# A change to a kernel

A Trainium2 kernel in Tile for eight cores. Each change is traced through the code before it is run; then its result is given, and at the end why.

## The inputs

From the reference program:

~~~python
D_MODEL = 1024
BATCH = 1
SEQ = 1024
DEPTH = 1
DN_HEADS = 8
DN_DK = 128
DN_DV = 128
DN_CONV = 4
DN_CHUNK = 64
DIL_GROUPS = ((128, 1), (512, 4), (2048, 16))
DIL_HEADS = 4
DIL_DH = 128
ATT_BLOCK = 128
NORM_EPS = 1e-6
N_DIL = len(DIL_GROUPS)
DN_QK_W = DN_HEADS * DN_DK
DN_V_W = DN_HEADS * DN_DV
DIL_W = DIL_HEADS * DIL_DH
PROJ_SIZES = (DN_QK_W, DN_QK_W, DN_V_W, DN_V_W, DN_HEADS, DN_HEADS,
              N_DIL * DIL_W, N_DIL * DIL_W, N_DIL * DIL_W, DIL_W, D_MODEL, D_MODEL)
PROJ_W = sum(PROJ_SIZES)
kernel_name = "hybrid_deltanet_dilated_alibi_block"
_drawn_inputs = setup_float32
def setup_float32(seed: int = 0) -> dict:
    key = jax.random.key(0)
    ks = jax.random.split(key, 12)
    f32 = jnp.float32
    x = jax.random.normal(ks[0], (BATCH, SEQ, D_MODEL), f32)
    norm_w = 1.0 + 0.01 * jax.random.normal(ks[1], (DEPTH, D_MODEL), f32)
    w_in = jax.random.normal(ks[2], (DEPTH, D_MODEL, PROJ_W), f32) * D_MODEL ** -0.5
    conv_w = jax.random.normal(ks[3], (DEPTH, DN_CONV, 2 * DN_QK_W + DN_V_W), f32) * DN_CONV ** -0.5
    a_log = jnp.log(jax.random.uniform(ks[4], (DEPTH, DN_HEADS), f32, 1.0, 16.0))
    dt = jnp.exp(jax.random.uniform(ks[5], (DEPTH, DN_HEADS), f32, np.log(1e-3), np.log(1e-1)))
    dt_bias = dt + jnp.log(-jnp.expm1(-dt))
    dn_norm_w = 1.0 + 0.01 * jax.random.normal(ks[6], (DEPTH, DN_DV), f32)
    w_o_dn = jax.random.normal(ks[7], (DEPTH, DN_V_W, D_MODEL), f32) * DN_V_W ** -0.5
    w_o_dil = jax.random.normal(ks[8], (DEPTH, DIL_W, D_MODEL), f32) * DIL_W ** -0.5
    w_out = jax.random.normal(ks[9], (DEPTH, D_MODEL, D_MODEL), f32) * D_MODEL ** -0.5
    final_norm_w = 1.0 + 0.01 * jax.random.normal(ks[10], (D_MODEL,), f32)
    return {"x": x, "norm_w": norm_w, "w_in": w_in, "conv_w": conv_w, "a_log": a_log,
            "dt_bias": dt_bias, "dn_norm_w": dn_norm_w, "w_o_dn": w_o_dn, "w_o_dil": w_o_dil,
            "w_out": w_out, "final_norm_w": final_norm_w}
def setup_float32(seed=0):
    import zlib
    import numpy as np
    out = dict(_drawn_inputs(seed))
    spreads = {}
    factors = {'norm_w': 8.0, 'dn_norm_w': 8.0, 'final_norm_w': 5.84}
    for name, (base, spread) in spreads.items():
        noise = np.random.default_rng([zlib.crc32(name.encode()), seed]).standard_normal(out[name].shape)
        drawn = base * np.exp(spread * noise) if base else spread * noise
        out[name] = __import__('jax').numpy.asarray(drawn.astype(out[name].dtype))
    for name, factor in factors.items():
        out[name] = (out[name] * factor).astype(out[name].dtype)
    return out
def setup_inputs():
    return {k: jnp.asarray(v).astype(jnp.bfloat16) for k, v in setup_float32(0).items()}
~~~

## The kernel

This version passes the check below. Parts that the changes do not touch are left out, as marked.

~~~python
import numpy as np
import concourse.bass as bass
from concourse import mybir
BF = mybir.dt.bfloat16
F32 = mybir.dt.float32
F16 = mybir.dt.float16
ACTF = mybir.ActivationFunctionType
ALU = mybir.AluOpType
AX = mybir.AxisListType
EPS = 1e-6
C_QA, C_KA, C_VA, C_ZA, C_BA = 0, 1024, 2048, 3072, 4096
C_QB, C_KB, C_VB, C_ZB, C_GA, C_GB = 4112, 5648, 7184, 8720, 9232, 10256
LEVELS = (2, 4, 8, 16, 32, 64)
def input_shard_spec():
    return {}
def _tables():
    import ml_dtypes
    bf = ml_dtypes.bfloat16
    t = np.arange(128)
    ident = np.eye(128, dtype=np.float32)
    minc = (t[:, None] <= t[None, :]).astype(np.float32)
    msx = (t[:, None] > t[None, :]).astype(np.float32)
    tok = np.array([4 * l + c for c in range(4) for l in range(32)])
    perm = np.zeros((128, 128), np.float32)
    perm[tok, t] = 1.0
    sq = np.concatenate([perm, ident, minc[tok], msx[tok], 1e30 * msx], axis=1).astype(bf)
    sqf = np.concatenate([minc[tok], perm.T], axis=1).astype(np.float32)
# ... lines 28 to 32 left out
    for b, m in zip(LEVELS, lv[1:]):
        odd = np.arange(128).reshape(-1, 2, b)[:, 1].reshape(-1)
        cols.append(np.tile(m.T[:, odd], (1, 4)))
    masks = np.concatenate(cols, axis=1).astype(np.uint16)
    BIG = 1e30
    L = np.arange(128)
# ... lines 39 to 47 left out
    def g1(lq, lk):
        d = lq[:, None] - lk[None, :]
        return np.where((d >= 0) & (d <= 128), d, BIG)
    def g2(lq, lk):
        d = lq[:, None] - lk[None, :]
        ok = (d >= 0) & (d % 4 == 0) & (d // 4 <= 128)
        return np.where(ok, d // 4, BIG)
# ... lines 55 to 59 left out
    for p in range(8):
        for g in range(3):
            slopes[p, :, g] = -sl[g * 4 + p // 2] * dil[g]
    return sq, sqf, masks, d0.astype(bf), d12.astype(bf), slopes
def kernel(tc, ins, outs):
    nc = tc.nc
    x, w_in = ins["x"][0], ins["w_in"][0]
    out = outs[0][0]
    sq_np, sqf_np, mk_np, d0_np, d12_np, slopes_np = _tables()
    sq_d = nc.inline_tensor(sq_np, "c_sq")
    sqf_d = nc.inline_tensor(sqf_np, "c_sqf")
    mk_d = nc.inline_tensor(mk_np, "c_mk")
    d0_d = nc.inline_tensor(d0_np, "c_d0")
    d12_d = nc.inline_tensor(d12_np, "c_d12")
    sl_d = nc.inline_tensor(slopes_np, "c_sl")
    pid = nc.partition_id()
    hd = nc.snap(pid // 2)
    par = nc.snap(pid % 2)
    NL = 1 + len(LEVELS)
    import contextlib
    es = contextlib.ExitStack()
    with es:
        const = es.enter_context(tc.sbuf_pool(name="const", bufs=1))
        big = es.enter_context(tc.sbuf_pool(name="big", bufs=1))
# ... lines 84 to 88 left out
        def PA(shape, dt=F32):
            return psA.tile(shape, dt, name="pa", tag="pa")
        def PB(shape, dt=F32):
            return psB.tile(shape, dt, name="pb", tag="pb")
        def PC(shape, dt=F32):
            return psC.tile(shape, dt, name="pc", tag="pc")
        xs = big.tile([128, 8, 1024], BF, name="xs", tag="xs")
        sq = const.tile([128, 640], BF, name="sq")
        sqf = const.tile([128, 256], F32, name="sqf")
        mk = const.tile([128, 128 + (NL - 1) * 256], mybir.dt.uint16, name="mk")
        nw8 = const.tile([8, 128], BF, name="nw8")
        def load_x(n):
            nc.sync.dma_start(out=xs[:, n, :], in_=x[n * 128:(n + 1) * 128, :])
        def load_cols(t, col):
            nc.sync.dma_start(out=t, in_=w_in.rearrange("(k p) c -> p k c", p=128)[:, :, col])
        dnww = big.tile([128, 4, 8, 128], BF, name="dnww", tag="dnw")
        wk_a, wv_a, wq_a, wz_a = (dnww[:, i] for i in range(4))
        wba = const.tile([128, 8, 16], BF, name="wba")
        cw = const.tile([128, 3, 4], BF, name="cw")
        hp = const.tile([128, 2], BF, name="hp")
        dnw = const.tile([128, 1], BF, name="dnw_")
        warm = const.tile([128, 1], F32, name="warm")
# ... lines 111 to 113 left out
        load_x(1)
        nc.sync.dma_start(out=sq[:, 0:256], in_=sq_d[:, 0:256])
        load_x(2)
        nc.sync.dma_start(out=nw8[:], in_=ins["norm_w"][0].rearrange("(k p) -> k p", p=128))
        for n in range(3, 8):
            load_x(n)
        load_cols(wk_a, bass.ds(C_KA + pid * 128, 128))
        load_cols(wba[:], slice(C_BA, C_BA + 16))
        nc.sync.dma_start(out=sq[:, 256:640], in_=sq_d[:, 256:640])
        for i in (1, 2, 0):
            nc.sync.dma_start(out=cw[:, i, :], in_=ins["conv_w"][0].rearrange("j c -> c j")[bass.ds(pid * 128 + i * 1024, 128), :])
        nc.sync.dma_start(out=sqf[:], in_=sqf_d[:, :])
        nc.sync.dma_start(out=hp[:, 0:1], in_=ins["a_log"][0:1, bass.ds(pid, 1)].to_broadcast([128, 1]))
        nc.sync.dma_start(out=hp[:, 1:2], in_=ins["dt_bias"][0:1, bass.ds(pid, 1)].to_broadcast([128, 1]))
        load_cols(wv_a, bass.ds(C_VA + pid * 128, 128))
        nc.sync.dma_start(out=mk[:], in_=mk_d[:, :])
        attw = big.tile([128, 10, 8, 128], BF, name="attw", tag="attw")
        for g in range(3):
            load_cols(attw[:, 3 + g], bass.ds(C_KB + g * 512 + hd * 128, 128))
            load_cols(attw[:, g], bass.ds(C_QB + g * 512 + hd * 128, 128))
        load_cols(wq_a, bass.ds(C_QA + pid * 128, 128))
        for g in range(3):
            load_cols(attw[:, 6 + g], bass.ds(C_VB + g * 512 + hd * 128, 128))
        load_cols(attw[:, 9], bass.ds(C_ZB + hd * 128, 128))
        load_cols(wz_a, bass.ds(C_ZA + pid * 128, 128))
        nc.sync.dma_start(out=dnw[:], in_=ins["dn_norm_w"].rearrange("o c -> c o"))
        wqb, wkb, wvb, wzb = [attw[:, i] for i in range(3)], [attw[:, 3 + i] for i in range(3)], [attw[:, 6 + i] for i in range(3)], attw[:, 9]
        d0 = const.tile([128, 2, 1152], BF, name="d0")
        for a in range(2):
            nc.sync.dma_start(out=d0[:, a, :], in_=d0_d[bass.ds(par, 1), a].rearrange("o p f -> (o p) f"))
        d12 = const.tile([128, 768], BF, name="d12")
        nc.sync.dma_start(out=d12[:], in_=d12_d[:, :])
        slope = const.tile([128, 3], F32, name="slope")
        nc.sync.dma_start(out=slope[:], in_=sl_d[bass.ds(pid, 1)].rearrange("o p f -> (o p) f"))
        wg = [big.tile([128, 8, 1024], BF, name="wga", tag="xs"), big.tile([128, 8, 1024], BF, name="wgb", tag="wgb")]
        for i in range(2):
            for k in range(0, 8, 4):
                nc.sync.dma_start(out=wg[i][:, k:k + 4, :], in_=w_in[k * 128:(k + 4) * 128, C_GA + i * 1024:C_GA + i * 1024 + 1024].rearrange("(k p) c -> p k c", p=128))
        xo = big.tile([128, 1024], BF, name="xo")
        nc.sync.dma_start(out=xo[:], in_=x[bass.ds(pid * 128, 128), :])
        fnw = const.tile([128, 1024], BF, name="fnw")
        nc.sync.dma_start(out=fnw[:], in_=ins["final_norm_w"][:].unsqueeze(0).to_broadcast([128, 1024]))
        perm, ident, minc, msx, negm = (sq[:, i * 128:(i + 1) * 128] for i in range(5))
        negm = negm.unsqueeze(1).to_broadcast([128, 4, 128])
        mincf, permTf = sqf[:, 0:128], sqf[:, 128:256]
        lvm = [mk[:, 0:128].unsqueeze(1).to_broadcast([128, 4, 128])] + [mk[:, 128 + i * 256:384 + i * 256] for i in range(NL - 1)]
        mh = const.tile([128, 16], F32, name="mh")
        nc.gpsimd.memset(mh[:], -0.5)
        wpow = const.tile([128, 1], F32, name="wpow")
        nc.gpsimd.memset(wpow[:], 1.0)
        nc.gpsimd.tensor_tensor(out=wpow[:], in0=wpow[:], in1=mh[:, 0:1], op=ALU.pow)
        ones = const.tile([128, 128], BF, name="ones")
        nc.gpsimd.memset(ones[:], 1.0)
        onesf = const.tile([128, 128], F32, name="onesf")
        nc.gpsimd.memset(onesf[:], 1.0)
        id16 = const.tile([128, 128], F16, name="id16")
        nc.gpsimd.tensor_copy(out=id16[:], in_=ident)
        identb = ident.unsqueeze(1).to_broadcast([128, 4, 128])
        Tb = [big.tile([128, 4, 128], BF, name=f"Tb{hf}") for hf in range(2)]
        Qb = [[big.tile([128, 4, 128], BF, name=f"Qb{hf}_{i}") for i in range(NL - 1)] for hf in range(2)]
        def after(inst, prev):
            tc.add_manual_dep(inst.ins, prev.ins.name, mybir.DependencyInfo(mybir.DependencyClass.NoSync, mybir.DependencyReason.DATA), reason="order")
            return inst
        def rsqrt(dst, src, n):
            return nc.gpsimd.tensor_tensor(out=dst, in0=src, in1=mh[:, 0:n], op=ALU.pow)
        hT = big.tile([128, 8, 1024], F16, name="hT", tag="hT")
        nwf = const.tile([128, 8], F32, name="nwf")
        wz = const.tile([128, 512], BF, name="wz")
        nc.vector.memset(wz[:], 0.0)
        junkA = wk.tile([128, 1024], BF, name="junkA", tag="t2k")
        junkD = wk.tile([128, 1024], BF, name="junkD", tag="t2k")
        ss = const.tile([128, 8], F32, name="ss")
        rs = const.tile([128, 8], F32, name="rs")
        dgn = big.tile([128, 8, 128], F16, name="dgn", tag="NN")
        def square(n):
            if n in (1, 3, 5):
                nc.vector.scalar_tensor_tensor(out=junkD[:], in0=xs[:, n, :], scalar=1.0, in1=xs[:, n, :], op0=ALU.mult, op1=ALU.mult, accum_out=ss[:, n:n + 1])
            else:
                nc.scalar.activation(junkA[:], xs[:, n, :], ACTF.Square, accum_out=ss[:, n:n + 1])
        def rstd(qr):
            sl = slice(2 * qr, 2 * qr + 2)
            nc.gpsimd.tensor_scalar(out=rs[:, sl], in0=ss[:, sl], scalar1=1024 * EPS, scalar2=None, op0=ALU.add)
            rsqrt(rs[:, sl], rs[:, sl], 2)
            n = 2 * qr
            nc.gpsimd.tensor_scalar(out=dgn[:, n, :], in0=perm, scalar1=rs[:, n:n + 1], scalar2=None, op0=ALU.mult)
        def diag(n):
            nc.vector.tensor_scalar(out=dgn[:, n, :], in0=perm, scalar1=rs[:, n:n + 1], scalar2=None, op0=ALU.mult)
        def turn(qr, j):
            pt = (PB if j % 2 == 0 else PC)([128, 2, 2, 128])
            for k2 in range(2):
                for n in range(2):
                    nc.tensor.matmul(pt[:, k2, n, :], xs[:, 2 * qr + n, (2 * j + k2) * 128:(2 * j + k2 + 1) * 128], dgn[:, 2 * qr + n, :], start=True, stop=True)
            return qr, j, pt
        def evac(qr, j, pt):
            if j % 2:
                for k2 in range(2):
                    k = 2 * j + k2
                    nc.scalar.activation(hT[:, k, qr * 256:(qr + 1) * 256], pt[:, k2].rearrange("p n c -> p (n c)"), ACTF.Copy, scale=nwf[:, k:k + 1])
            else:
                nc.vector.tensor_tensor(out=hT[:, 2 * j:2 * j + 2, qr * 256:(qr + 1) * 256], in0=pt[:].rearrange("p k n c -> p k (n c)"),
                                        in1=nwf[:, 2 * j:2 * j + 2].unsqueeze(2).to_broadcast([128, 2, 256]), op=ALU.mult)
        def idle(n, cols=512):
            for i in range(n):
                nc.tensor.matmul(pw[:, 0:cols], wz[:, 0:128], wz[:, 0:cols], start=True, stop=True)
        wbas = const.tile([128, 8, 2], BF, name="wbas")
        hpf = const.tile([128, 2], F32, name="hpf")
        ea = const.tile([128, 1], F32, name="ea")
        def proj(w, name):
            u = wk.tile([128, 1032], BF, name="u", tag="u")
            nc.gpsimd.memset(u[:, 0:8], 0.0)
            for hf in range(2):
                p = PA([128, 512])
                for k in range(8):
                    nc.tensor.matmul(p[:], w[:, k, :], hT[:, k, hf * 512:(hf + 1) * 512], start=(k == 0), stop=(k == 7))
                nc.scalar.copy(u[:, 8 + hf * 512:520 + hf * 512].rearrange("p (n l c) -> p n l c", n=4, c=4), p[:].rearrange("p (n c l) -> p n l c", n=4, c=4))
            return u
        def conv(u, idx, name):
            s = big.tile([128, 1024], BF, name=f"s_{name}")
            for hf in range(2):
                p = PA([128, 512])
                for i in range(4):
                    o = 5 + i + hf * 512
                    nc.tensor.matmul(p[:], dg[:, idx * 4 + i, :], u[:, o:o + 512], start=(i == 0), stop=(i == 3))
                th = wk.tile([128, 512], BF, name="th")
                nc.scalar.activation(th[:], p[:], ACTF.Tanh)
                nc.vector.scalar_tensor_tensor(out=s[:, hf * 512:(hf + 1) * 512], in0=th[:], scalar=1.0, in1=p[:], op0=ALU.add, op1=ALU.mult)
            return s
        def sumsq(s):
            s2 = wk.tile([128, 1024], BF, name="s2", tag="hx")
            p = PB([128, 8])
            for n in range(8):
                if n % 4 == 0:
                    nc.scalar.activation(s2[:, n * 128:n * 128 + 512], s[:, n * 128:n * 128 + 512], ACTF.Square)
                nc.tensor.matmul(p[:, n:n + 1], s2[:, n * 128:(n + 1) * 128], ones[:, 0:1], start=True, stop=True)
            return p
        def uview(u, hf):
            return u[:, 8 + hf * 512:520 + hf * 512].rearrange("p (n l c) -> p n l c", n=4, c=4)
        def cview(p):
            return p[:].rearrange("p (n c l) -> p n l c", n=4, c=4)
        uk = wk.tile([128, 1032], BF, name="u", tag="u")
        uv = wk.tile([128, 1032], BF, name="u", tag="u")
        kT = big.tile([128, 1024], BF, name="s_k")
        def kconv(hf):
            p = PA([128, 512])
            for i in range(4):
                o = 5 + i + hf * 512
                nc.tensor.matmul(p[:], dg[:, 4 + i, :], uk[:, o:o + 512], start=(i == 0), stop=(i == 3))
            return p, wk.tile([128, 512], BF, name="th")
        def ktanh(c):
            nc.scalar.activation(c[1][:], c[0][:], ACTF.Tanh)
        def ksilu(hf, p, th):
            nc.vector.scalar_tensor_tensor(out=kT[:, hf * 512:(hf + 1) * 512], in0=th[:], scalar=1.0, in1=p[:], op0=ALU.add, op1=ALU.mult)
        bap = const.tile([128, 8], F32, name="bap")
        beta = const.tile([128, 8], F32, name="beta")
        sp = const.tile([128, 8], F32, name="sp")
        nea = const.tile([128, 1], F32, name="nea")
        spb = sp[:].unsqueeze(2).to_broadcast([128, 8, 128])
        msg = big.tile([128, 8, 128], BF, name="msg")
        gam = big.tile([128, 8, 128], BF, name="gam")
        s2 = wk.tile([128, 1024], BF, name="s2", tag="hx")
        ssk = const.tile([128, 8], F32, name="ssk")
        cc_ = const.tile([128, 8], F32, name="cc_")
        NN = big.tile([128, 8, 128], BF, name="NN")
        cwf = const.tile([128, 3, 4], F32, name="cwf")
        dg = const.tile([128, 12, 128], BF, name="dg")
        U = [None, None]
        fills = Tb + Qb[0] + Qb[1]
        def fill(n):
            for t_ in fills[:n]:
                nc.vector.tensor_copy(out=t_[:], in_=identb)
            del fills[:n]
        def gamma_mm(hf):
            sl = slice(hf * 4, hf * 4 + 4)
            p = PB([128, 4, 128])
            nc.tensor.matmul(p[:], minc, msg[:, sl, :], start=True, stop=True)
            return p
        def kscale(hf):
            sl = slice(hf * 4, hf * 4 + 4)
            p = PC([128, 4])
            for n in range(4):
                nc.tensor.matmul(p[:, n:n + 1], s2[:, hf * 512 + n * 128:hf * 512 + (n + 1) * 128], ones[:, 0:1], start=True, stop=True)
            nc.vector.tensor_scalar(out=ssk[:, sl], in0=p[:], scalar1=EPS, scalar2=None, op0=ALU.add)
            rk2 = sm.tile([128, 4], F32, name="rk2")
            nc.vector.reciprocal(rk2[:], ssk[:, sl])
            nc.vector.scalar_tensor_tensor(out=cc_[:, sl], in0=rk2[:], scalar=-1.0, in1=beta[:, sl], op0=ALU.mult, op1=ALU.mult)
        def kk(hf):
            p = PC([128, 4, 128])
            for c in range(4):
                ts = slice((hf * 4 + c) * 128, (hf * 4 + c + 1) * 128)
                nc.tensor.matmul(p[:, c, :], kT[:, ts], kT[:, ts], start=True, stop=True)
            return p
        def tbase(hf, p):
            for c in range(4):
                n = hf * 4 + c
                nc.vector.scalar_tensor_tensor(out=NN[:, n, :], in0=p[:, c, :], scalar=cc_[:, n:n + 1], in1=gam[:, n, :], op0=ALU.mult, op1=ALU.mult)
            nc.vector.copy_predicated(out=Tb[hf][:], mask=lvm[0], data=NN[:, hf * 4:hf * 4 + 4, :])
        def ubase(hf):
            p = PB([128, 4, 128], BF)
            for c in range(4):
                nc.tensor.transpose(p[:, c, :], Tb[hf][:, c, :], ident)
            u = big.tile([128, 4, 128], BF, name=f"U{hf}")
            nc.scalar.copy(u[:], p[:])
            U[hf] = u
        def half(ap, b, par_):
            return ap.rearrange("p c (k e b) -> p (c k) e b", e=2, b=b)[:, :, par_, :]
        def halfc(ap, c, b, par_):
            return ap[:, c, :].rearrange("p (k e b) -> p k e b", e=2, b=b)[:, :, par_, :]
        def level(i, hf, part):
            b = LEVELS[i - 1]
            t, u, q_ = Tb[hf], U[hf], Qb[hf][i - 1]
            sh = dict(k=64 // b, b=b)
            if part == 0:
                p = PB([128, 256])
                for c in range(4):
                    nc.tensor.matmul(p[:, c * 64:(c + 1) * 64].rearrange("p (k b) -> p k b", **sh), NN[:, hf * 4 + c, :], halfc(u, c, b, 1), start=True, stop=True)
                nc.vector.copy_predicated(out=half(q_[:], b, 1), mask=lvm[i].rearrange("p (k b) -> p k b", b=b), data=p[:].rearrange("p (k b) -> p k b", b=b))
                return
            p = PB([128, 256])
            for c in range(4):
                nc.tensor.matmul(p[:, c * 64:(c + 1) * 64].rearrange("p (k b) -> p k b", **sh), t[:, c, :], halfc(q_, c, b, 1), start=True, stop=True)
            nc.scalar.copy(half(u[:], b, 1), p[:].rearrange("p (k b) -> p k b", b=b))
            if i < NL - 1:
                p = PB([128, 256])
                for c in range(4):
                    nc.tensor.matmul(p[:, c * 64:(c + 1) * 64].rearrange("p (k b) -> p k b", **sh), q_[:, c, :], halfc(t, c, b, 0), start=True, stop=True)
                if hf:
                    nc.vector.tensor_copy(out=half(t[:], b, 0), in_=p[:].rearrange("p (k b) -> p k b", b=b))
                else:
                    nc.scalar.copy(half(t[:], b, 0), p[:].rearrange("p (k b) -> p k b", b=b))
        def vproj(p, hf, ks):
            for k in ks:
                nc.tensor.matmul(p[:], wv_a[:, k, :], hT[:, k, hf * 512:(hf + 1) * 512], start=(k == 0), stop=(k == 7))
        ET = mybir.EngineType
        with tc.manual_schedule(engines={ET.PE, ET.Activation, ET.DVE, ET.Pool}):
            pw = psA.tile([128, 512], F32, name="pw", tag="pa")
# ... lines 349 to 354 left out
            pn = PB([128, 8])
            nc.tensor.matmul(pn[:], nw8[:], ident[0:8, 0:8], start=True, stop=True)
            nc.vector.tensor_scalar(out=nwf[:], in0=pn[:], scalar1=32.0, scalar2=None, op0=ALU.mult)
            diag(1)
            square(3)
            rstd(1)
            square(4)
            pt = []
            for j in range(4):
                pt.append(turn(0, j))
                idle(1, 256)
            evac(*pt[1])
            evac(*pt[3])
            evac(*pt[0])
            diag(3)
            square(6)
# ... lines 371 to 373 left out
            rstd(3)
            nc.gpsimd.memset(uk[:, 0:8], 0.0)
            nc.gpsimd.memset(uv[:, 0:8], 0.0)
            nc.gpsimd.tensor_scalar(out=cwf[:], in0=cw[:], scalar1=0.5, scalar2=None, op0=ALU.mult)
            for i in (4, 5, 6, 7):
                nc.gpsimd.tensor_scalar(out=dg[:, i, :], in0=ident, scalar1=cwf[:, i // 4, i % 4:i % 4 + 1], scalar2=None, op0=ALU.mult)
            evac(*pt[2])
            pt = []
            for j in range(4):
                pt.append(turn(1, j))
                idle(1, 512)
            evac(*pt[0])
            diag(5)
            evac(*pt[2])
            evac(*pt[1])
            evac(*pt[3])
            diag(7)
            nc.vector.tensor_copy(out=wbas[:], in_=wba[:].rearrange("p k (s h) -> p k s h", s=2)[:, :, :, bass.ds(pid, 1)].rearrange("p k s o -> p k (s o)"))
            pk0 = PA([128, 512])
            for j in range(4):
                evac(*turn(2, j))
                for k in (2 * j, 2 * j + 1):
                    nc.tensor.matmul(pk0[:], wk_a[:, k, :], hT[:, k, 0:512], start=(k == 0), stop=(k == 7))
            pba = PC([128, 8, 2])
            def ba(n):
                for k in range(8):
                    nc.tensor.matmul(pba[:, n, :], hT[:, k, n * 128:(n + 1) * 128], wbas[:, k, :], start=(k == 0), stop=(k == 7))
            for j in range(4):
                evac(*turn(3, j))
                ba(j)
            nc.scalar.copy(uview(uk, 0), cview(pk0))
            nc.vector.tensor_copy(out=hpf[:], in_=hp[:])
            c0 = kconv(0)
            for n in range(4, 8):
                ba(n)
            nc.scalar.activation(sp[:], pba[:, :, 1], ACTF.Softplus, bias=hpf[:, 1:2])
            nc.vector.tensor_copy(out=bap[:], in_=pba[:, :, 0])
            nc.scalar.activation(ea[:], hpf[:, 0:1], ACTF.Exp)
            nc.vector.tensor_scalar(out=nea[:], in0=ea[:], scalar1=-1.0, scalar2=None, op0=ALU.mult)
            pk1 = PA([128, 512])
            for k in range(8):
                nc.tensor.matmul(pk1[:], wk_a[:, k, :], hT[:, k, 512:1024], start=(k == 0), stop=(k == 7))
                if k == 3:
                    pbe = PB([128, 8])
                    nc.tensor.matmul(pbe[:], permTf, bap[:], start=True, stop=True)
            for hf in range(2):
                nc.vector.tensor_tensor(out=msg[:, hf * 4:hf * 4 + 4, :], in0=msx.unsqueeze(1).to_broadcast([128, 4, 128]), in1=spb[:, hf * 4:hf * 4 + 4, :], op=ALU.mult)
            g0 = gamma_mm(0)
            ktanh(c0)
            ksilu(0, *c0)
            fill(2)
            nc.scalar.activation(beta[:], pbe[:], ACTF.Tanh, scale=0.5)
            nc.vector.tensor_scalar(out=beta[:], in0=beta[:], scalar1=0.5, scalar2=0.5, op0=ALU.mult, op1=ALU.add)
            nc.scalar.activation(gam[:, 0:4, :], g0[:], ACTF.Exp, scale=nea[:])
            nc.scalar.activation(s2[:, 0:512], kT[:, 0:512], ACTF.Square)
            nc.scalar.copy(uview(uk, 1), cview(pk1))
            g1 = gamma_mm(1)
            kk0 = kk(0)
            kscale(0)
            c1 = kconv(1)
            ktanh(c1)
            tbase(0, kk0)
            nc.scalar.activation(gam[:, 4:8, :], g1[:], ACTF.Exp, scale=nea[:])
            pv0 = PA([128, 512])
            vproj(pv0, 0, range(0, 4))
            ubase(0)
            ksilu(1, *c1)
            fill(6)
            nc.scalar.activation(s2[:, 512:1024], kT[:, 512:1024], ACTF.Square)
            vproj(pv0, 0, range(4, 8))
            kk1 = kk(1)
            kscale(1)
            level(1, 0, 0)
            fill(6)
            tbase(1, kk1)
            nc.scalar.copy(uview(uv, 0), cview(pv0))
            pv1 = PA([128, 512])
            vproj(pv1, 1, range(0, 4))
            level(1, 0, 1)
            ubase(1)
            vproj(pv1, 1, range(4, 8))
            nc.scalar.copy(uview(uv, 1), cview(pv1))
        for i in range(1, NL):
            for hf in range(2):
                if i > 1 or hf:
                    level(i, hf, 0)
                    level(i, hf, 1)
        for i in (8, 9, 10, 11, 0, 1, 2, 3):
            nc.gpsimd.tensor_scalar(out=dg[:, i, :], in0=ident, scalar1=cwf[:, i // 4, i % 4:i % 4 + 1], scalar2=None, op0=ALU.mult)
        rk = const.tile([128, 8], F32, name="rk")
        rsqrt(rk[:], ssk[:], 8)
        br = const.tile([128, 8], F32, name="br")
        nc.vector.tensor_tensor(out=br[:], in0=beta[:], in1=rk[:], op=ALU.mult)
        vT = conv(uv, 2, "v")
        vb = big.tile([128, 8, 128], BF, name="vb", tag="msg")
        pv = PB([128, 8, 128], BF)
        for n in range(8):
            nc.tensor.transpose(pv[:, n, :], vT[:, n * 128:(n + 1) * 128], ident)
        nc.vector.tensor_tensor(out=vb[:], in0=pv[:], in1=br[:].unsqueeze(2).to_broadcast([128, 8, 128]), op=ALU.mult)
        hTp = big.tile([128, 8, 2, 256], F16, name="hTp")
        for k in range(8):
            nc.gpsimd.tensor_copy(out=hTp[:, k].rearrange("p a (n l) -> p n a l", n=8), in_=hT[:, k].rearrange("p (n a q l) -> p q n a l", n=8, a=2, q=2)[:, bass.ds(par, 1)].rearrange("p q n a l -> p (q n) a l"))
        qb, kb, vv = [], [], []
        for g_ in range(3):
            p = PA([128, 512])
            for k in range(8):
                nc.tensor.matmul(p[:], wqb[g_][:, k, :], hTp[:, k].rearrange("p a l -> p (a l)"), start=(k == 0), stop=(k == 7))
            t = big.tile([128, 2, 256], F16, name=f"qb{g_}")
            nc.scalar.activation(t[:].rearrange("p a l -> p (a l)"), p[:], ACTF.Copy, scale=128 ** -0.5)
            qb.append(t)
            if g_ == 0:
                t = big.tile([128, 1024], F16, name="kb0")
                for hf in range(2):
                    p = PA([128, 512])
                    for k in range(8):
                        nc.tensor.matmul(p[:], wkb[0][:, k, :], hT[:, k, hf * 512:(hf + 1) * 512], start=(k == 0), stop=(k == 7))
                    nc.scalar.copy(t[:, hf * 512:(hf + 1) * 512], p[:])
            else:
                p = PA([128, 512])
                for k in range(8):
                    nc.tensor.matmul(p[:], wkb[g_][:, k, :], hTp[:, k].rearrange("p a l -> p (a l)"), start=(k == 0), stop=(k == 7))
                t = big.tile([128, 2, 256], F16, name=f"kb{g_}")
                nc.scalar.copy(t[:].rearrange("p a l -> p (a l)"), p[:])
            kb.append(t)
        def scores(a, B):
            q0, q1, q2 = (qb[i][:, a, B * 128:(B + 1) * 128] for i in range(3))
            n0, nk = (512, 128) if B == 0 else (640, 256)
            W = n0 + 2 * nk
            ks = 0 if B == 0 else 384
            s = wk.tile([128, 1152], F32, name="s")
            pieces = [(q0, kb[0][:, ks:ks + 512], d0[:, a, B * 512:B * 512 + 512], 0, 512, 0)]
            if B:
                pieces.append((q0, kb[0][:, ks + 512:ks + 640], d0[:, a, 1024:1152], 512, 128, 0))
            o1 = 0 if B == 0 else 128
            pieces.append((q1, kb[1][:, a, 0:nk], d12[:, o1:o1 + nk], n0, nk, 1))
            pieces.append((q2, kb[2][:, a, 0:nk], d12[:, 384 + o1:384 + o1 + nk], n0 + nk, nk, 2))
            for qq, kk, dd, off, wd, g_ in pieces:
                p = PC([128, 512])
                nc.tensor.matmul(p[:, 0:wd], qq, kk, start=True, stop=True)
                nc.vector.scalar_tensor_tensor(out=s[:, off:off + wd], in0=dd, scalar=slope[:, g_:g_ + 1], in1=p[:, 0:wd], op0=ALU.mult, op1=ALU.add)
            nm = sm.tile([128, 1], F32, name="nm")
            nc.vector.tensor_reduce(out=nm[:], in_=s[:, 0:W], axis=AX.X, op=ALU.max, negate=True)
            pr = wk.tile([128, 1152], F16, name="pr", tag="hx")
            den = sm.tile([128, 1], F32, name="den")
            nc.scalar.activation(pr[:, 0:W], s[:, 0:W], ACTF.Exp, bias=nm[:], accum_out=den[:])
            rd = sm.tile([128, 1], F32, name="rd")
            nc.vector.reciprocal(rd[:], den[:])
            return W, ks, n0, nk, pr, rd
        def values():
            t = big.tile([128, 8, 128], BF, name="vb0")
            for hf in range(2):
                p = PA([128, 4, 128])
                for c in range(4):
                    n = hf * 4 + c
                    for k in range(8):
                        nc.tensor.matmul(p[:, c, :], hT[:, k, n * 128:(n + 1) * 128], wvb[0][:, k, :], start=(k == 0), stop=(k == 7))
                nc.vector.tensor_copy(out=t[:, hf * 4:hf * 4 + 4, :], in_=p[:])
            vv.append(t)
            for g_ in (1, 2):
                p = PA([128, 4, 128])
                for c in range(4):
                    for k in range(8):
                        nc.tensor.matmul(p[:, c, :], hTp[:, k, c // 2, (c % 2) * 128:(c % 2 + 1) * 128], wvb[g_][:, k, :], start=(k == 0), stop=(k == 7))
                t = big.tile([128, 4, 128], BF, name=f"vb{g_}")
                nc.vector.tensor_copy(out=t[:], in_=p[:])
                vv.append(t)
            zb = big.tile([128, 4, 128], BF, name="zb")
            p = PA([128, 4, 128])
            for c in range(4):
                for k in range(8):
                    nc.tensor.matmul(p[:, c, :], hTp[:, k, c // 2, (c % 2) * 128:(c % 2 + 1) * 128], wzb[:, k, :], start=(k == 0), stop=(k == 7))
            th = wk.tile([128, 4, 128], BF, name="th")
            nc.scalar.activation(th[:], p[:], ACTF.Tanh, scale=0.5)
            nc.vector.scalar_tensor_tensor(out=zb[:], in0=th[:], scalar=1.0, in1=p[:], op0=ALU.add, op1=ALU.mult)
            return zb
        obS = big.tile([128, 8, 2, 32], BF, name="obS")
        def attend(a, B, st):
            W, ks, n0, nk, pr, rd = st
            nb = W // 128
            pT = wk.tile([128, 9, 128], F16, name="pT", tag="t2k")
# ... lines 554 to 565 left out
            ob = sm.tile([128, 128], BF, name="ob")
# ... lines 567 to 573 left out
        gcl = const.tile([128, 16], F32, name="gcl")
        nc.vector.tensor_copy(out=gcl[:], in_=pg[:])
        ee = const.tile([128, 24], F32, name="ee")
        nc.scalar.activation(ee[:, 0:16], gcl[:], ACTF.Exp, scale=nea[:])
        gd = const.tile([128, 8], F32, name="gd")
        nc.vector.tensor_tensor(out=gd[:], in0=gcl[:, 8:16], in1=gcl[:, 0:8], op=ALU.subtract)
        nc.scalar.activation(ee[:, 16:24], gd[:], ACTF.Exp, scale=nea[:])
        ce = const.tile([128, 8], F32, name="ce")
        nc.vector.tensor_tensor(out=ce[:], in0=cc_[:], in1=ee[:, 0:8], op=ALU.mult)
        kw = big.tile([128, 8, 128], BF, name="kw")
        kd = big.tile([128, 8, 128], BF, name="kd")
# ... lines 585 to 589 left out
        wT = big.tile([128, 8, 128], BF, name="wT", tag="gam")
        uu, mx_ = [], []
        for hf in range(2):
            wn = big.tile([128, 4, 128], BF, name=f"wn{hf}", tag=f"Qb{hf}_0")
# ... lines 594 to 597 left out
            u_ = big.tile([128, 4, 128], BF, name=f"uu{hf}", tag=f"Qb{hf}_2")
# ... lines 599 to 603 left out
            m_ = big.tile([128, 4, 128], BF, name=f"mx{hf}", tag=f"Qb{hf}_1")
# ... lines 605 to 609 left out
        for hf in range(2):
# ... lines 611 to 614 left out
        Sb = [big.tile([128, 4, 128], BF, name=f"Sb{hf}", tag=f"Qb{hf}_3") for hf in range(2)]
        S32 = None
        for n in range(7):
# ... lines 618 to 620 left out
            S32_n = wk.tile([128, 128], F32, name="S32")
# ... lines 622 to 631 left out
        mg = big.tile([128, 8, 128], BF, name="mg")
        nc.gpsimd.tensor_tensor(out=mg[:], in0=minc.unsqueeze(1).to_broadcast([128, 8, 128]), in1=spb, op=ALU.mult)
        gamT = big.tile([128, 8, 128], BF, name="gamT")
        eg = big.tile([128, 8, 128], BF, name="eg")
        for hf in range(2):
# ... lines 637 to 646 left out
        qe = const.tile([128, 8], F32, name="qe")
        nc.vector.tensor_scalar(out=qe[:], in0=pq2[:], scalar1=EPS, scalar2=EPS * 128, op0=ALU.add, op1=ALU.mult)
        qdT = big.tile([128, 1024], BF, name="qdT")
        nc.vector.tensor_tensor(out=qdT[:], in0=qT[:], in1=eg[:].rearrange("p n t -> p (n t)"), op=ALU.mult)
        aq = big.tile([128, 8, 128], BF, name="aq")
        for hf in range(2):
# ... lines 653 to 662 left out
        zT = big.tile([128, 1024], BF, name="zT")
        for hf in range(2):
# ... lines 665 to 667 left out
            th = wk.tile([128, 512], BF, name="th")
# ... lines 669 to 673 left out
        dnwf = const.tile([128, 1], F32, name="dnwf")
        nc.vector.tensor_scalar(out=dnwf[:], in0=dnw[:], scalar1=0.5, scalar2=None, op0=ALU.mult)
        oaT = big.tile([128, 8, 128], BF, name="oaT", tag="eg")
        for hf in range(2):
# ... lines 678 to 682 left out
            vn = big.tile([128, 4, 128], BF, name=f"vn{hf}", tag=f"Qb{hf}_4")
# ... lines 684 to 690 left out
            so = sm.tile([128, 4], F32, name="so")
            for c in range(4):
                junk2 = sm.tile([128, 128], BF, name="junk2")
                nc.scalar.activation(junk2[:], po[:, c, :], ACTF.Square, accum_out=so[:, c:c + 1])
            mo = sm.tile([128, 4], F32, name="mo")
            nc.vector.scalar_tensor_tensor(out=mo[:], in0=so[:], scalar=1.0 / 128, in1=qe[:, sl], op0=ALU.mult, op1=ALU.add)
            ro = sm.tile([128, 4], F32, name="ro")
            rsqrt(ro[:], mo[:], 4)
            og = wk.tile([128, 4, 128], BF, name="og", tag="th")
# ... lines 700 to 706 left out
        RG = [list(range(8))]
# ... lines 708 to 710 left out
        oaG = big.tile([128, 8, 128], BF, name="oaG", tag="s_k")
        tile_mesh_alltoall_device(tc, oaG[:], oaT[:], replica_groups=RG)
        attend(1, 1, st3)
        obG = big.tile([128, 8, 64], BF, name="obG")
        tile_mesh_alltoall_device(tc, obG[:], obS[:].rearrange("p s a l -> p s (a l)"), replica_groups=RG)
        wod = big.tile([128, 8, 1024], BF, name="wod", tag="attw")
        nc.sync.dma_start(out=wod[:], in_=ins["w_o_dn"][0].rearrange("(k p) c -> p k c", p=128))
        wol = big.tile([128, 4, 1024], BF, name="wol", tag="dnw")
        nc.sync.dma_start(out=wol[:], in_=ins["w_o_dil"][0].rearrange("(k p) c -> p k c", p=128))
        wou = big.tile([128, 8, 1024], BF, name="wou", tag="hT")
        nc.sync.dma_start(out=wou[:], in_=ins["w_out"][0].rearrange("(k p) c -> p k c", p=128))
        hTo = big.tile([128, 8, 128], F16, name="hTo")
        for k in range(8):
            nc.gpsimd.tensor_copy(out=hTo[:, k, :].rearrange("p (l c) -> p c l", c=4), in_=hT[:, k, bass.ds(pid * 128, 128)].rearrange("p (c l) -> p c l", c=4))
        tg = big.tile([128, 16, 128], BF, name="tg", tag="tg")
# ... lines 726 to 732 left out
        ev = big.tile([128, 8, 1024], BF, name="ev", tag="wgb")
        for r in range(1, 8):
            nc.vector.memset(ev[:, r, :], 0.0)
        mT = big.tile([128, 8, 128], BF, name="mT", tag="s_q")
        for q2_ in range(2):
# ... lines 738 to 749 left out
            m1 = wk.tile([128, 4, 128], F32, name="m1", tag="s")
            nc.vector.scalar_tensor_tensor(out=m1[:], in0=tg[:, 8 + q2_ * 4:12 + q2_ * 4, :], scalar=1.0, in1=pb_[:], op0=ALU.add, op1=ALU.mult)
            m2 = wk.tile([128, 4, 128], F32, name="m2", tag="s")
            nc.vector.scalar_tensor_tensor(out=m2[:], in0=tg[:, sl, :], scalar=1.0, in1=pa_[:], op0=ALU.add, op1=ALU.mult)
            nc.vector.tensor_tensor(out=mT[:, sl, :], in0=m1[:], in1=m2[:], op=ALU.add)
        xr = wk.tile([128, 1024], F32, name="xr", tag="s")
        ssx = const.tile([128, 2], F32, name="ssx")
        for hf in range(2):
# ... lines 758 to 761 left out
            junk = wk.tile([128, 1024], BF, name="junk", tag="t2k")
            nc.scalar.activation(junk[:, 0:512], xr[:, hf * 512:(hf + 1) * 512], ACTF.Square, accum_out=ssx[:, hf:hf + 1])
        mx = sm.tile([128, 1], F32, name="mx")
        nc.vector.tensor_tensor(out=mx[:], in0=ssx[:, 0:1], in1=ssx[:, 1:2], op=ALU.add)
        nc.vector.tensor_scalar(out=mx[:], in0=mx[:], scalar1=1.0 / 1024, scalar2=EPS, op0=ALU.mult, op1=ALU.add)
        rx = sm.tile([128, 1], F32, name="rx")
        rsqrt(rx[:], mx[:], 1)
        y = big.tile([128, 1024], BF, name="y", tag="hTo")
# ... lines 770 to 788 left out
~~~

## The check

Each version is built for the chip and then run in the instruction-level simulator with its race detector on. The run must end, and the outputs must be finite and agree with the reference within bounds. A version can fail by a data race, a semaphore race, a deadlock, NaN or inf, wrong values, a read of memory that it has not written, or a refusal by the build. The simulator fills memory that was never written with NaN and refuses most reads of bytes that still belong to an earlier tile. Tile gives a tile its slot at its first write; tiles of one tag take their slots in the order in which the code first writes them, while other ready work may be reordered; a deadlock over slots is found when the kernel is built. The race detector takes semaphore waits and drains, with what follows from them, as order. Queue order serves between TensorE's matmuls and transposes, except in the row-tile case below; on another engine it does not order a compute instruction's write after an earlier compute instruction's read, whatever the distance. It also counts as data races, when nothing orders them, two engines on one PSUM bank and 32-partition quadrant, reads included; two matmuls from different row tiles of one tiling mode into one bank and quadrant; and two Pool instructions in which different Q7 cores both read or both write the same 16 partitions, the cores being counted from each operand's start partition. A wait on an engine's compute instruction covers its earlier compute instructions. Most reads of SBUF or PSUM bytes last written under another tensor's name are refused, padding included.

## Change 1, to the kernel above

~~~diff
--- before.py
+++ after.py
@@ -119,16 +119,17 @@
             load_x(n)
         load_cols(wk_a, bass.ds(C_KA + pid * 128, 128))
         load_cols(wba[:], slice(C_BA, C_BA + 16))
-        nc.sync.dma_start(out=sq[:, 256:640], in_=sq_d[:, 256:640])
+        load_cols(wv_a, bass.ds(C_VA + pid * 128, 128))
         for i in (1, 2, 0):
             nc.sync.dma_start(out=cw[:, i, :], in_=ins["conv_w"][0].rearrange("j c -> c j")[bass.ds(pid * 128 + i * 1024, 128), :])
-        nc.sync.dma_start(out=sqf[:], in_=sqf_d[:, :])
+        nc.sync.dma_start(out=sq[:, 256:640], in_=sq_d[:, 256:640])
         nc.sync.dma_start(out=hp[:, 0:1], in_=ins["a_log"][0:1, bass.ds(pid, 1)].to_broadcast([128, 1]))
         nc.sync.dma_start(out=hp[:, 1:2], in_=ins["dt_bias"][0:1, bass.ds(pid, 1)].to_broadcast([128, 1]))
-        load_cols(wv_a, bass.ds(C_VA + pid * 128, 128))
-        nc.sync.dma_start(out=mk[:], in_=mk_d[:, :])
+        nc.sync.dma_start(out=sqf[:], in_=sqf_d[:, :])
         attw = big.tile([128, 10, 8, 128], BF, name="attw", tag="attw")
         for g in range(3):
+            if g == 1:
+                nc.sync.dma_start(out=mk[:], in_=mk_d[:, :])
             load_cols(attw[:, 3 + g], bass.ds(C_KB + g * 512 + hd * 128, 128))
             load_cols(attw[:, g], bass.ds(C_QB + g * 512 + hd * 128, 128))
         load_cols(wq_a, bass.ds(C_QA + pid * 128, 128))
@@ -184,7 +185,7 @@
         junkD = wk.tile([128, 1024], BF, name="junkD", tag="t2k")
         ss = const.tile([128, 8], F32, name="ss")
         rs = const.tile([128, 8], F32, name="rs")
-        dgn = big.tile([128, 8, 128], F16, name="dgn", tag="NN")
+        dgn = [big.tile([128, 128], F16, name=f"dgn{n}", tag=f"dgn{n}") for n in range(8)]
         def square(n):
             if n in (1, 3, 5):
                 nc.vector.scalar_tensor_tensor(out=junkD[:], in0=xs[:, n, :], scalar=1.0, in1=xs[:, n, :], op0=ALU.mult, op1=ALU.mult, accum_out=ss[:, n:n + 1])
@@ -195,14 +196,14 @@
             nc.gpsimd.tensor_scalar(out=rs[:, sl], in0=ss[:, sl], scalar1=1024 * EPS, scalar2=None, op0=ALU.add)
             rsqrt(rs[:, sl], rs[:, sl], 2)
             n = 2 * qr
-            nc.gpsimd.tensor_scalar(out=dgn[:, n, :], in0=perm, scalar1=rs[:, n:n + 1], scalar2=None, op0=ALU.mult)
+            nc.gpsimd.tensor_scalar(out=dgn[n][:], in0=perm, scalar1=rs[:, n:n + 1], scalar2=None, op0=ALU.mult)
         def diag(n):
-            nc.vector.tensor_scalar(out=dgn[:, n, :], in0=perm, scalar1=rs[:, n:n + 1], scalar2=None, op0=ALU.mult)
+            nc.vector.tensor_scalar(out=dgn[n][:], in0=perm, scalar1=rs[:, n:n + 1], scalar2=None, op0=ALU.mult)
         def turn(qr, j):
             pt = (PB if j % 2 == 0 else PC)([128, 2, 2, 128])
             for k2 in range(2):
                 for n in range(2):
-                    nc.tensor.matmul(pt[:, k2, n, :], xs[:, 2 * qr + n, (2 * j + k2) * 128:(2 * j + k2 + 1) * 128], dgn[:, 2 * qr + n, :], start=True, stop=True)
+                    nc.tensor.matmul(pt[:, k2, n, :], xs[:, 2 * qr + n, (2 * j + k2) * 128:(2 * j + k2 + 1) * 128], dgn[2 * qr + n][:], start=True, stop=True)
             return qr, j, pt
         def evac(qr, j, pt):
             if j % 2:
@@ -326,8 +327,8 @@
                 p = PB([128, 256])
                 for c in range(4):
                     nc.tensor.matmul(p[:, c * 64:(c + 1) * 64].rearrange("p (k b) -> p k b", **sh), NN[:, hf * 4 + c, :], halfc(u, c, b, 1), start=True, stop=True)
-                nc.vector.copy_predicated(out=half(q_[:], b, 1), mask=lvm[i].rearrange("p (k b) -> p k b", b=b), data=p[:].rearrange("p (k b) -> p k b", b=b))
-                return
+                r_ = nc.vector.copy_predicated(out=half(q_[:], b, 1), mask=lvm[i].rearrange("p (k b) -> p k b", b=b), data=p[:].rearrange("p (k b) -> p k b", b=b))
+                return r_
             p = PB([128, 256])
             for c in range(4):
                 nc.tensor.matmul(p[:, c * 64:(c + 1) * 64].rearrange("p (k b) -> p k b", **sh), t[:, c, :], halfc(q_, c, b, 1), start=True, stop=True)
@@ -340,6 +341,10 @@
                     nc.vector.tensor_copy(out=half(t[:], b, 0), in_=p[:].rearrange("p (k b) -> p k b", b=b))
                 else:
                     nc.scalar.copy(half(t[:], b, 0), p[:].rearrange("p (k b) -> p k b", b=b))
+        kb0 = big.tile([128, 1024], F16, name="kb0")
+        def kbproj(p, hf, ks):
+            for k in ks:
+                nc.tensor.matmul(p[:], wkb[0][:, k, :], hT[:, k, hf * 512:(hf + 1) * 512], start=(k == 0), stop=(k == 7))
         def vproj(p, hf, ks):
             for k in ks:
                 nc.tensor.matmul(p[:], wv_a[:, k, :], hT[:, k, hf * 512:(hf + 1) * 512], start=(k == 0), stop=(k == 7))
@@ -389,23 +394,23 @@
             evac(*pt[3])
             diag(7)
             nc.vector.tensor_copy(out=wbas[:], in_=wba[:].rearrange("p k (s h) -> p k s h", s=2)[:, :, :, bass.ds(pid, 1)].rearrange("p k s o -> p k (s o)"))
+            nc.vector.tensor_copy(out=hpf[:], in_=hp[:])
             pk0 = PA([128, 512])
             for j in range(4):
                 evac(*turn(2, j))
                 for k in (2 * j, 2 * j + 1):
                     nc.tensor.matmul(pk0[:], wk_a[:, k, :], hT[:, k, 0:512], start=(k == 0), stop=(k == 7))
+            nc.scalar.copy(uview(uk, 0), cview(pk0))
+            pv0 = PA([128, 512])
+            for j in range(4):
+                evac(*turn(3, j))
+                vproj(pv0, 0, (2 * j, 2 * j + 1))
             pba = PC([128, 8, 2])
-            def ba(n):
+            for n in range(8):
                 for k in range(8):
                     nc.tensor.matmul(pba[:, n, :], hT[:, k, n * 128:(n + 1) * 128], wbas[:, k, :], start=(k == 0), stop=(k == 7))
-            for j in range(4):
-                evac(*turn(3, j))
-                ba(j)
-            nc.scalar.copy(uview(uk, 0), cview(pk0))
-            nc.vector.tensor_copy(out=hpf[:], in_=hp[:])
             c0 = kconv(0)
-            for n in range(4, 8):
-                ba(n)
+            nc.scalar.copy(uview(uv, 0), cview(pv0))
             nc.scalar.activation(sp[:], pba[:, :, 1], ACTF.Softplus, bias=hpf[:, 1:2])
             nc.vector.tensor_copy(out=bap[:], in_=pba[:, :, 0])
             nc.scalar.activation(ea[:], hpf[:, 0:1], ACTF.Exp)
@@ -434,36 +439,37 @@
             ktanh(c1)
             tbase(0, kk0)
             nc.scalar.activation(gam[:, 4:8, :], g1[:], ACTF.Exp, scale=nea[:])
-            pv0 = PA([128, 512])
-            vproj(pv0, 0, range(0, 4))
+            pv1 = PA([128, 512])
+            vproj(pv1, 1, range(0, 4))
             ubase(0)
             ksilu(1, *c1)
             fill(6)
             nc.scalar.activation(s2[:, 512:1024], kT[:, 512:1024], ACTF.Square)
-            vproj(pv0, 0, range(4, 8))
+            vproj(pv1, 1, range(4, 8))
             kk1 = kk(1)
             kscale(1)
             level(1, 0, 0)
             fill(6)
             tbase(1, kk1)
-            nc.scalar.copy(uview(uv, 0), cview(pv0))
-            pv1 = PA([128, 512])
-            vproj(pv1, 1, range(0, 4))
+            nc.scalar.copy(uview(uv, 1), cview(pv1))
+            pkb = PA([128, 512])
+            kbproj(pkb, 0, range(0, 4))
             level(1, 0, 1)
             ubase(1)
-            vproj(pv1, 1, range(4, 8))
-            nc.scalar.copy(uview(uv, 1), cview(pv1))
+            kbproj(pkb, 0, range(4, 8))
+            nc.scalar.copy(kb0[:, 0:512], pkb[:])
+            level(1, 1, 0)
+            last = level(2, 0, 0)
         for i in range(1, NL):
             for hf in range(2):
-                if i > 1 or hf:
+                if i + hf > 2:
                     level(i, hf, 0)
+                if i + hf > 1:
                     level(i, hf, 1)
-        for i in (8, 9, 10, 11, 0, 1, 2, 3):
-            nc.gpsimd.tensor_scalar(out=dg[:, i, :], in0=ident, scalar1=cwf[:, i // 4, i % 4:i % 4 + 1], scalar2=None, op0=ALU.mult)
         rk = const.tile([128, 8], F32, name="rk")
         rsqrt(rk[:], ssk[:], 8)
         br = const.tile([128, 8], F32, name="br")
-        nc.vector.tensor_tensor(out=br[:], in0=beta[:], in1=rk[:], op=ALU.mult)
+        after(nc.vector.tensor_tensor(out=br[:], in0=beta[:], in1=rk[:], op=ALU.mult), last)
         vT = conv(uv, 2, "v")
         vb = big.tile([128, 8, 128], BF, name="vb", tag="msg")
         pv = PB([128, 8, 128], BF)
@@ -473,6 +479,8 @@
         hTp = big.tile([128, 8, 2, 256], F16, name="hTp")
         for k in range(8):
             nc.gpsimd.tensor_copy(out=hTp[:, k].rearrange("p a (n l) -> p n a l", n=8), in_=hT[:, k].rearrange("p (n a q l) -> p q n a l", n=8, a=2, q=2)[:, bass.ds(par, 1)].rearrange("p q n a l -> p (q n) a l"))
+        for i in (8, 9, 10, 11, 0, 1, 2, 3):
+            nc.gpsimd.tensor_scalar(out=dg[:, i, :], in0=ident, scalar1=cwf[:, i // 4, i % 4:i % 4 + 1], scalar2=None, op0=ALU.mult)
         qb, kb, vv = [], [], []
         for g_ in range(3):
             p = PA([128, 512])
@@ -482,12 +490,10 @@
             nc.scalar.activation(t[:].rearrange("p a l -> p (a l)"), p[:], ACTF.Copy, scale=128 ** -0.5)
             qb.append(t)
             if g_ == 0:
-                t = big.tile([128, 1024], F16, name="kb0")
-                for hf in range(2):
-                    p = PA([128, 512])
-                    for k in range(8):
-                        nc.tensor.matmul(p[:], wkb[0][:, k, :], hT[:, k, hf * 512:(hf + 1) * 512], start=(k == 0), stop=(k == 7))
-                    nc.scalar.copy(t[:, hf * 512:(hf + 1) * 512], p[:])
+                t = kb0
+                p = PA([128, 512])
+                kbproj(p, 1, range(8))
+                nc.scalar.copy(t[:, 512:1024], p[:])
             else:
                 p = PA([128, 512])
                 for k in range(8):
~~~

### Trace

1. The hunks, in diff order.
- DMA order on the sync queue: `wv_a` goes earlier; `sq[:, 256:640]`, `sqf` and `mk` go later, with `mk` between the g=0 and g=1 loads of `attw`.
- `dgn`: one [128, 8, 128] F16 tile of tag "NN" becomes eight [128, 128] tiles, tags dgn0 to dgn7, in `big`.
- `rstd`, `diag`, `turn`: indices become `dgn[n][:]`.
- `level`: part 0 returns its `copy_predicated` instruction.
- `kb0` is declared earlier, and a helper `kbproj` is added.
- Manual block, first part: the `hpf` copy moves up, `uview(uk, 0)` moves up, `pv0` is accumulated during `turn(3, j)`, and all `pba` matmuls follow.
- Manual block, second part: `pv1` takes the place of `pv0`, `pkb` the place of `pv1`, and `level(1, 1, 0)` and `level(2, 0, 0)` are added, the latter kept as `last`.
- The level loop gets new guards; the loop writing `dg` for 8..11, 0..3 is removed here; `br` gets a manual dependency on `last`.
- The same `dg` loop is inserted after the `hTp` copies.
- The g_=0 branch computes only the second half of `kb0`.

2. DMA order. Are any loads lost? `wv_a`, `sq[:, 256:640]`, `sqf` and `mk` each appear once in the new text. `mk` is issued at g=1, before any compute line reads `lvm`. Each reader still stands later in the code than its load, so its data dependency is recorded with a semaphore wait. No load waits for compute, since `attw` is the first tile of its tag and `wga`, which reuses tag "xs", still comes after them all. Nothing is lost.

3. `dgn`. Does each `turn` find its diagonals? `turn(0, j)` reads dgn[0] and dgn[1]; `diag(1)` is printed before it. `turn(1)` reads 2 and 3: `rstd(1)` writes 2 and `diag(3)` writes 3. `turn(2)` reads 4 and 5, and `diag(5)` is printed. `turn(3)` reads 6 and 7: `rstd(3)` and `diag(7)`. The writers of 0 and 4 lie in left-out lines, calling the same functions. `NN` no longer shares a slot, which removes a wait. Growth is 8 × 256 B = 2 KiB per partition. The total cannot be formed, because the `bufs` of wk and sm are left out.

4. PSUM tiles of tag "pa". Can an added one wait for a release that stands behind it on the same queue? Order of first writes: pw, pk0, pv0, c0, pk1, c1, pv1, pkb. With two slots, as a hard case, c0 follows pk0, whose copy `uview(uk, 0)` is written before pv0. pk1 follows pv0, whose copy to `uv` is issued before pk1 and depends only on matmuls already issued. c1 follows c0, and `ksilu(0, *c0)` stands before `kconv(1)`. pv1 follows pk1, copied by `uview(uk, 1)`. pkb follows c1, whose `ksilu(1, *c1)` stands before it. No cycle is visible, though the `bufs` line itself is left out.

5. Accumulation groups. `vproj(pv0, 0, (2 * j, 2 * j + 1))` runs k = 0,1; 2,3; 4,5; 6,7, with start at k=0 and stop at k=7. Between them come `turn` matmuls with start=True into PB or PC tiles, never into pv0's bank, because two live tiles do not share a bank. By the Trainium skill's page on PSUM, the start flag clears bits of its own bank and quadrants only, so pv0's sum survives. vproj(pv0, 0) reads hT columns 0 to 511, written by the quarters 0 and 1. `kbproj` follows the same pattern and reads `wkb[0]`, which is attw[:, 3], loaded at g=0.

6. `pba`. All eight n now come after `turn(3, 3)`. Each n uses its own two columns and has start at k=0. A later start clears bits of finished groups, whose data stays. `hpf` is copied before the Softplus reads it. This hunk holds.

7. Levels. Is each of the 6 × 2 pairs done once, in order? Inside the block: (1,0) parts 0 and 1, (1,1) part 0, (2,0) part 0. In the loop, i=1 hf=0 has a sum of 1, so neither part runs. i=1 hf=1 has 2, so only part 1. i=2 hf=0 has 2, so only part 1. i=2 hf=1 has 3, so both. i=6 hf=1 has 7, so both. `level(2, 0, 0)` reads U[0] after `level(1, 0, 1)` has updated it. The identity fills: 2 + 6 + 6 = 14 tiles, all of `fills`, precede it. The set is complete.

8. `after(... , last)`: `last` is the returned instruction and has `.ins`, used in the same manner as `inst`. The edge points from a later traced instruction to an earlier one on the same engine, so it closes no cycle.

9. `kb0`. Columns 0:512 are written by `nc.scalar.copy(kb0[:, 0:512], pkb[:])` and 512:1024 by `nc.scalar.copy(t[:, 512:1024], p[:])`, where t is kb0. Both halves come before `scores` can read `kb[0]`.

10. The moved `dg` loop. Who writes dg[:, 8:12] before its first read? Writers printed: `for i in (4, 5, 6, 7):` in the manual block covers 4..7. The second loop, `for i in (8, 9, 10, 11, 0, 1, 2, 3):`, now stands after the `hTp` copies. The readers: `kconv` uses `dg[:, 4 + i, :]`, which is 4..7 and served. `vT = conv(uv, 2, "v")` uses `dg[:, idx * 4 + i, :]` with idx=2, so 8, 9, 10, 11. That call stands above `vb`, above the `pv` transposes, and above `hTp`.

11. Could the builder place the Pool writes first? Dependencies come from the order in which instructions are traced. The conv matmul is traced as a reader with no earlier writer of those bytes, and the later Pool write becomes a write after a read, which must wait for the matmul. So the order is forced the wrong way. Could a left-out line write them? The left-out lines before this point in the manual block stand before `cwf` is written, and `cwf` supplies the taps; the printed lines from there to `conv(uv, 2, "v")` contain no other write to `dg`.

12. First trip of that conv: hf=0, i=0, the stationary operand is dg[:, 8, :], 256 B per partition in a `const` tile with its own tag, with slot 4..7 written only. The bytes 8..11 have never been written; the simulator holds NaN there. The matmul reads them on every schedule. If the read itself were let through, `th` and vT would be NaN.

13. The idx=0 taps of `dg` (0..3) belong to the q convolution, whose call is not printed; nothing printed reads them before the moved loop.

14. Weighing. The slot order, the level loop, the accumulation groups and `kb0` all close. The read of dg[:, 8:12] ahead of its only writer is certain on every schedule. The forecast is a refused read of memory never written, with NaN on the way as the nearest alternative name for the same fault. An SBUF overflow from the 2 KiB of `dgn` is only a remote possibility.

Verdict before the run: it reads memory that it has not written, or goes out of bounds (chance of passing: 3 in 100).

### Result

The version read memory that it had not written, or went out of bounds.

~~~text
concourse.bass_interp.WorkerFailure: Worker process crashed during simulation: 1 (exit code 1), 2 (exit code 1), 3 (exit code 1), 4 (exit code 1), 5 (exit code 1), 6 (exit code 1), 7 (exit code 1), 8 (exit code 1)
Worker 1 raised RuntimeError: Attempt to read data for sbuf tensor dg_277 (id: 76) accessed memory that's uninitialized
(The other workers' errors are in this exception's `raised`, and on stderr.)
~~~

## Trying a fix

Steps 10 to 12 found this fault: the message's sbuf tensor dg_277, uninitialized on all eight workers, is `dg`, whose columns 8 to 11 `conv(uv, 2, "v")` reads before the moved Pool loop. A repair must write those four ahead of that call; 0 to 3 may stay in the loop after `hTp`.

~~~diff
--- before.py
+++ after.py
@@ -467,4 +467,6 @@
                 if i + hf > 1:
                     level(i, hf, 1)
+        for i in (8, 9, 10, 11):
+            nc.gpsimd.tensor_scalar(out=dg[:, i, :], in0=ident, scalar1=cwf[:, i // 4, i % 4:i % 4 + 1], scalar2=None, op0=ALU.mult)
         rk = const.tile([128, 8], F32, name="rk")
         rsqrt(rk[:], ssk[:], 8)
@@ -480,5 +482,5 @@
         for k in range(8):
             nc.gpsimd.tensor_copy(out=hTp[:, k].rearrange("p a (n l) -> p n a l", n=8), in_=hT[:, k].rearrange("p (n a q l) -> p q n a l", n=8, a=2, q=2)[:, bass.ds(par, 1)].rearrange("p q n a l -> p (q n) a l"))
-        for i in (8, 9, 10, 11, 0, 1, 2, 3):
+        for i in (0, 1, 2, 3):
             nc.gpsimd.tensor_scalar(out=dg[:, i, :], in0=ident, scalar1=cwf[:, i // 4, i % 4:i % 4 + 1], scalar2=None, op0=ALU.mult)
         qb, kb, vv = [], [], []
~~~

The four v taps are now traced as writers before the v convolution, so its matmuls wait for them. The q taps stay behind the `hTp` copies; the q convolution is not printed but likely stands later, since `qT` is first read near `qdT`. Remaining risks are a q convolution in a left-out line before the loop, the 2 KiB more of `dgn`, and a fault hidden behind the first, such as the early `level(2, 0, 0)`. None looks strong. Chance of passing: 85 in 100.

The patched version passed the check.

The pass confirms that the v taps alone were missing where they were read, and that diagonals 0 to 3 may stay behind the `hTp` copies, which the try inferred from the first printed read of `qT`, since the q convolution is left out. The patched version was not run on a chip. The patch cures the fault. It gives up part of the change: four Pool writes return ahead of `rk` and the `hTp` copies. By the code they could also stand in the manual block, once `cwf` is written.

## Why change 1 failed

The deciding rule is the check's own: a matmul's read of bytes that were never written is refused. Tile records dependencies in the order in which the code is traced, so only a write traced before the read can serve it. Before the change, the loop stood just above `rk` and the v convolution, which protected the read. On a chip, by the code's order, the v convolution would multiply by leftover bytes instead of the taps (not run).

The trace in hindsight. The forecast was right. Step 10 decided it, by listing the writers of `dg` against `conv(uv, 2, "v")`; step 11 closed the escape that the builder might place the Pool writes first, and step 12 followed the first read. Step 3 (writers of dgn 0 and 4), step 4 (the `bufs` line) and step 13 (the q convolution) rested on left-out lines. The patched version keeps the reordered loads, the eight `dgn` tiles, the early `pv0`, the level guards, `after(..., last)`, the split `kb0` and the late writes of diagonals 0 to 3, so the doubts of steps 2 to 9 and 13, and the space doubt in step 14, are settled for the check.

To carry over. When a loop that fills slices of a shared constant tile is moved down, expand the index expression of each reader, here `idx * 4 + i`, and confirm that every slice read has a writer traced before it. A write traced later cannot serve the read, whichever engine issues it.
